# Weight sums of the feed-forward up-projection's seven-product blocks moved from the Vector engine to accumulating DMAs on the Pool queue, with matching sign changes in the activation forms and recombination

A Trainium2 kernel in raw Bass, reviewed for correctness before it was run.

## The reference

~~~python
import jax, jax.numpy as jnp
from jax import lax
import numpy as np
D_MODEL = 1024
BATCH = 1
SEQ = 512
DEPTH = 1
PLE_DIM = 256
SB_HEADS = 8
SB_HEAD_DIM = 64
SB_BLOCK = 128
RET_HEADS = 8
RET_QK_DIM = 64
RET_V_DIM = 128
RET_CHUNK = 128
ROPE_BASE = 10000.0
D_FF = 2816
CONV_WIDTH = 3
EPS = 1e-6
SB_W = SB_HEADS * SB_HEAD_DIM
RET_QK_W = RET_HEADS * RET_QK_DIM
RET_V_W = RET_HEADS * RET_V_DIM
IN_SPLITS = (SB_W, SB_W, SB_W, RET_QK_W, RET_QK_W, RET_V_W, RET_V_W, D_MODEL, D_MODEL)
D_IN = SB_W * 3 + RET_QK_W * 2 + RET_V_W * 2 + D_MODEL * 2
kernel_name = "hybrid_stickbreak_retention_convglu_ple"
def rmsnorm(x, gain):
    xf = x.astype(jnp.float32)
    xf = xf * lax.rsqrt(jnp.mean(xf * xf, axis=-1, keepdims=True) + EPS)
    return (xf * gain.astype(jnp.float32)).astype(x.dtype)
def head_rmsnorm(x, gain):
    xf = x.astype(jnp.float32)
    xf = xf * lax.rsqrt(jnp.mean(xf * xf, axis=-1, keepdims=True) + EPS)
    return (xf * gain.astype(jnp.float32)[None, :, None, :]).astype(x.dtype)
def split_cols(y):
    out = []
    off = 0
    for w in IN_SPLITS:
        out.append(y[..., off:off + w])
        off += w
    return out
def to_heads(t, n_heads):
    b, s, _ = t.shape
    return t.reshape(b, s, n_heads, -1).transpose(0, 2, 1, 3)
def from_heads(t):
    b, h, s, d = t.shape
    return t.transpose(0, 2, 1, 3).reshape(b, s, h * d)
def rotary(x):
    s, d = x.shape[2], x.shape[3]
    half = d // 2
    inv = ROPE_BASE ** (-jnp.arange(half, dtype=jnp.float32) * 2.0 / d)
    ang = jnp.arange(s, dtype=jnp.float32)[:, None] * inv[None, :]
    cos, sin = jnp.cos(ang), jnp.sin(ang)
    xf = x.astype(jnp.float32)
    x1, x2 = xf[..., :half], xf[..., half:]
    return jnp.concatenate([x1 * cos - x2 * sin, x1 * sin + x2 * cos], axis=-1).astype(x.dtype)
def stick_breaking_attention(q, k, v):
    s_len, d = q.shape[2], q.shape[3]
    scale = d ** -0.5
    outs = []
    for i in range(s_len // SB_BLOCK):
        t0 = i * SB_BLOCK
        n_keys = t0 + SB_BLOCK
        qb = q[:, :, t0:t0 + SB_BLOCK]
        kk = k[:, :, :n_keys]
        vv = v[:, :, :n_keys]
        z = jnp.einsum('bhtd,bhsd->bhts', qb, kk).astype(jnp.float32) * scale
        qpos = t0 + jnp.arange(SB_BLOCK)[:, None]
        kpos = jnp.arange(n_keys)[None, :]
        causal = kpos < qpos
        log_one_minus = jnp.where(causal, -jax.nn.softplus(z), 0.0)
        suffix = lax.cumsum(log_one_minus, axis=3, reverse=True) - log_one_minus
        log_a = jax.nn.log_sigmoid(z) + suffix
        a = jnp.where(causal, jnp.exp(log_a), 0.0).astype(v.dtype)
        outs.append(jnp.einsum('bhts,bhsd->bhtd', a, vv))
    return jnp.concatenate(outs, axis=2)
def retention_chunkwise(q, k, v):
    b, h, s_len, dk = q.shape
    dv = v.shape[3]
    c = RET_CHUNK
    n_chunks = s_len // c
    log_gamma = jnp.log1p(-jnp.exp2(-5.0 - jnp.arange(h, dtype=jnp.float32)))
    idx = jnp.arange(c, dtype=jnp.float32)
    diff = idx[:, None] - idx[None, :]
    d_local = jnp.where(diff >= 0.0,
                        jnp.exp(jnp.maximum(diff, 0.0)[None] * log_gamma[:, None, None]), 0.0)
    xi = jnp.exp((idx + 1.0)[None, :] * log_gamma[:, None])
    zeta = jnp.exp((c - 1.0 - idx)[None, :] * log_gamma[:, None])
    g_chunk = jnp.exp(c * log_gamma)
    def chunked(t):
        return jnp.moveaxis(t.reshape(b, h, n_chunks, c, t.shape[3]), 2, 0)
    def step(state, inp):
        qc, kc, vc = inp
        inner = jnp.einsum('bhid,bhjd->bhij', qc, kc) * d_local[None]
        y = (jnp.einsum('bhij,bhje->bhie', inner, vc)
             + jnp.einsum('bhid,bhde->bhie', qc, state) * xi[None, :, :, None])
        new_state = (state * g_chunk[None, :, None, None]
                     + jnp.einsum('bhjd,bhje->bhde', kc * zeta[None, :, :, None], vc))
        return new_state, y
    state0 = jnp.zeros((b, h, dk, dv), jnp.float32)
    _, ys = lax.scan(step, state0, (chunked(q), chunked(k), chunked(v)))
    return jnp.moveaxis(ys, 0, 2).reshape(b, h, s_len, dv).astype(v.dtype)
def causal_depthwise_conv(a, w, bias):
    s_len = a.shape[1]
    padded = jnp.pad(a, ((0, 0), (CONV_WIDTH - 1, 0), (0, 0)))
    out = bias
    for j in range(CONV_WIDTH):
        out = out + w[j] * padded[:, j:j + s_len]
    return out
def hybrid_layer(x, p_i, g_mix, w_in, sb_q_gain, sb_k_gain, ret_norm_gain,
                 w_branch_sb, w_branch_ret, w_out, g_ffn, w_up, conv_w, conv_b,
                 w_down, g_ple, w_ple_gate, w_ple_proj):
    h = rmsnorm(x, g_mix)
    q_sb, k_sb, v_sb, q_r, k_r, v_r, g_r, gate_sb, gate_ret = split_cols(h @ w_in)
    q_sb = head_rmsnorm(to_heads(q_sb, SB_HEADS), sb_q_gain)
    k_sb = head_rmsnorm(to_heads(k_sb, SB_HEADS), sb_k_gain)
    y_sb = from_heads(stick_breaking_attention(q_sb, k_sb, to_heads(v_sb, SB_HEADS)))
    q_r = rotary(to_heads(q_r, RET_HEADS))
    k_r = rotary(to_heads(k_r, RET_HEADS)) * (RET_QK_DIM ** -0.5)
    y_r = retention_chunkwise(q_r, k_r, to_heads(v_r, RET_HEADS))
    y_r = from_heads(head_rmsnorm(y_r, ret_norm_gain)) * jax.nn.silu(g_r)
    merged = (jax.nn.sigmoid(gate_sb) * (y_sb @ w_branch_sb)
              + jax.nn.sigmoid(gate_ret) * (y_r @ w_branch_ret))
    x = x + merged @ w_out
    h = rmsnorm(x, g_ffn)
    up = h @ w_up
    a, u = up[..., :D_FF], up[..., D_FF:]
    a = causal_depthwise_conv(a, conv_w, conv_b)
    x = x + (jax.nn.gelu(a) * u) @ w_down
    gate = jax.nn.sigmoid(rmsnorm(x, g_ple) @ w_ple_gate)
    x = x + gate * (p_i @ w_ple_proj)
    return x
def setup_inputs(seed: int = 0) -> dict:
    key = jax.random.key(seed)
    ks = jax.random.split(key, 20)
    def nrm(k, shape, fan_in):
        return jax.random.normal(k, shape, jnp.float32) * (fan_in ** -0.5)
    def gain(k, shape):
        return 1.0 + 0.1 * jax.random.normal(k, shape, jnp.float32)
    L = DEPTH
    return {
        "x": jax.random.normal(ks[0], (BATCH, SEQ, D_MODEL), jnp.float32),
        "p": jax.random.normal(ks[1], (DEPTH, BATCH, SEQ, PLE_DIM), jnp.float32),
        "g_mix": gain(ks[2], (L, D_MODEL)),
        "w_in": nrm(ks[3], (L, D_MODEL, D_IN), D_MODEL),
        "sb_q_gain": gain(ks[4], (L, SB_HEADS, SB_HEAD_DIM)),
        "sb_k_gain": gain(ks[5], (L, SB_HEADS, SB_HEAD_DIM)),
        "ret_norm_gain": gain(ks[6], (L, RET_HEADS, RET_V_DIM)),
        "w_branch_sb": nrm(ks[7], (L, SB_W, D_MODEL), SB_W),
        "w_branch_ret": nrm(ks[8], (L, RET_V_W, D_MODEL), RET_V_W),
        "w_out": nrm(ks[9], (L, D_MODEL, D_MODEL), D_MODEL),
        "g_ffn": gain(ks[10], (L, D_MODEL)),
        "w_up": nrm(ks[11], (L, D_MODEL, 2 * D_FF), D_MODEL),
        "conv_w": nrm(ks[12], (L, CONV_WIDTH, D_FF), CONV_WIDTH),
        "conv_b": 0.02 * jax.random.normal(ks[13], (L, D_FF), jnp.float32),
        "w_down": nrm(ks[14], (L, D_FF, D_MODEL), D_FF),
        "g_ple": gain(ks[15], (L, D_MODEL)),
        "w_ple_gate": nrm(ks[16], (L, D_MODEL, D_MODEL), D_MODEL),
        "w_ple_proj": nrm(ks[17], (L, PLE_DIM, D_MODEL), PLE_DIM),
    }
def reference(x, p, g_mix, w_in, sb_q_gain, sb_k_gain, ret_norm_gain, w_branch_sb,
              w_branch_ret, w_out, g_ffn, w_up, conv_w, conv_b, w_down, g_ple,
              w_ple_gate, w_ple_proj):
    for i in range(DEPTH):
        x = hybrid_layer(x, p[i], g_mix[i], w_in[i], sb_q_gain[i], sb_k_gain[i],
                         ret_norm_gain[i], w_branch_sb[i], w_branch_ret[i], w_out[i],
                         g_ffn[i], w_up[i], conv_w[i], conv_b[i], w_down[i], g_ple[i],
                         w_ple_gate[i], w_ple_proj[i])
    return x
_drawn_inputs = setup_inputs
def setup_inputs(seed=0):
    import zlib
    import numpy as np
    out = dict(_drawn_inputs(seed))
    spreads = {}
    factors = {'sb_q_gain': 3.773, 'sb_k_gain': 3.613, 'conv_b': 6.035, 'g_ple': 3.797}
    for name, (base, spread) in spreads.items():
        noise = np.random.default_rng([zlib.crc32(name.encode()), seed]).standard_normal(out[name].shape)
        drawn = base * np.exp(spread * noise) if base else spread * noise
        out[name] = __import__('jax').numpy.asarray(drawn.astype(out[name].dtype))
    for name, factor in factors.items():
        out[name] = (out[name] * factor).astype(out[name].dtype)
    return out
~~~

## The kernel before

This version passed the check below.

Parts that the change does not touch are left out, as marked.

~~~python
from contextlib import ExitStack
import concourse.bass as bass
from concourse import mybir
F32 = mybir.dt.float32
F32R = mybir.dt.float32r
I32 = mybir.dt.int32
ALU = mybir.AluOpType
ACT = mybir.ActivationFunctionType
P = 128
SEQ = 512
D = 1024
KD = D // P
NT = SEQ // P
PAIRS = 4
FB = 2816 // P
PB = 256 // P
EPS = 1e-6
RING = 3
SLOTS = 9
RAW_OF = {0: 0, 1: 1, 2: 2, 3: 3, 4: 4}
RAWS = 7
RAW_X = 7
EVACS = 7
# ... lines 24 to 28 left out
DOWN_K = (8, 8, 6)
DOWN_ORDER = [mt for p in range(3) for mt in ((2 * p, 1), (2 * p + 1, 1), (2 * p, 2), (2 * p + 1, 2),
                                              (2 * p, 0), (2 * p + 1, 0))]
DOWN_ORDER += [(6, 1), (7, 1), (6, 2), (6, 0), (7, 0), (7, 2)]
GATE_PAIRS = 5
UP_BLOCKS = (5, 7, 9, 11, 13, 15, 17)
DOWN_I = GATE_PAIRS + len(UP_BLOCKS)
PLE0 = DOWN0 + 3 * KD
PLET0 = DOWN0 + KD
T_H, T_YR, T_YS = 0, 8, 16
T_SBQ, T_SBK, T_SBV = 20, 21, 22
T_RQ, T_RK, T_RV = 23, 24, 25
T_AT = 27
T_YQ = 27
T_SQ = 31
T_FSQ = 30
T_SBE, T_RE = 14, 15
T_X0 = 8
T_M = 20
T_G = 8
T_P = 30
N_TILES = 32
A_X = 0
A_RAW, A_SQ, A_SQY, A_SWAP, A_Y = 0, 2, 3, 4, 5
A_FAC, A_COS, A_G, A_T = 9, 10, 12, 14
A_AT, A_CP = 14, 16
A_YE, A_YX = 16, 14
A_SG = (10, 14, 8)
A_RS, A_ACC, A_CONV, A_C, A_SQR, A_U = 8, 9, 10, 12, 13, 16
A_P = 14
A_S = (12, 5, 13, 6)
A_SNAP = 7
HALF = SEQ // 2
T_FORM = {1: 30, 2: 28, 4: 26}
A_SD = (10, 11, 12, 16)
A_SU = (13, 14, 15, 9)
A_USNAP = 17
T_UFORM = {1: 24, 2: 28, 3: 26, 4: 30}
A_GF = ((14, 17, 15), (9, 17, 13))
T_GFORM = {1: 30, 2: 4, 4: 6}
N_F32 = 18
H_DVE = 4
H_ORDER = (0, 1, 2, 4, 3, 5, 6, 7)
C_ONES, C_BLOCK, C_IDENT, C_NEGU, C_NEG1, C_MASK = range(6)
N_CONST = 6
G_MIX, G_FFN, G_PLE, G_RET, G_SBQ, G_SBK = 0, 8, 16, 24, 32, 36
N_GAIN = 40
def build(nc, xT, pT, w_in, w_a, w_b, w_out, w_up, w_down, w_pg, w_pp, g_mix, g_ffn, g_ple, g_ret, g_sbq, g_sbk,
          conv_w, conv_b, consts, decay, rope, outT):
    with ExitStack() as ctx:
        def sb(name, shape, dt):
            return ctx.enter_context(nc.sbuf_tensor(name, shape, dt))
        def sem(name):
            return ctx.enter_context(nc.semaphore(name))
# ... lines 83 to 100 left out
        bank = [ctx.enter_context(nc.psum_tensor(f"dense{b}", [P, SEQ], F32)) for b in range(3)]
        z = ctx.enter_context(nc.psum_tensor("z", [P, 2, SEQ], F32))
        aty = ctx.enter_context(nc.psum_tensor("aty", [P, 3, SEQ], F32))
# ... lines 104 to 127 left out
        s_zr, s_zd, s_rahi, s_ralo, s_vr, s_yr = (sem("s_zr"), sem("s_zd"), sem("s_rahi"), sem("s_ralo"), sem("s_vr"),
                                                  sem("s_yr"))
        s_yraw, s_ysq, s_ystat, s_yrs = sem("s_yraw"), sem("s_ysq"), sem("s_ystat"), sem("s_yrs")
        s_yqhi, s_yqlo = sem("s_yqhi"), sem("s_yqlo")
        s_silu, s_yn, s_yf, s_yrhi, s_yrlo = sem("s_silu"), sem("s_yn"), sem("s_yf"), sem("s_yrhi"), sem("s_yrlo")
        s_gate, s_sig, s_madd, s_mhi, s_mlo = sem("s_gate"), sem("s_sig"), sem("s_madd"), sem("s_mhi"), sem("s_mlo")
        s_read = sem("s_read")
        s_hsum, s_tsum, s_thi, s_tlo = sem("s_hsum"), sem("s_tsum"), sem("s_thi"), sem("s_tlo")
        s_ssum, s_shi, s_form = sem("s_ssum"), sem("s_shi"), sem("s_form")
        s_usum, s_uthi, s_utlo = sem("s_usum"), sem("s_uthi"), sem("s_utlo")
        s_uwhole = sem("s_uwhole")
        s_usnap, s_ucomb = sem("s_usnap"), sem("s_ucomb")
        s_gsum, s_gthi, s_gtlo, s_dx = sem("s_gsum"), sem("s_gthi"), sem("s_gtlo"), sem("s_dx")
        s_prod, s_snap, s_comb = sem("s_prod"), sem("s_snap"), sem("s_comb")
        s_xt, s_rsq, s_rehi, s_relo, s_acc = sem("s_xt"), sem("s_rsq"), sem("s_rehi"), sem("s_relo"), sem("s_acc")
        s_rst, s_rln, s_rrs = sem("s_rst"), sem("s_rln"), sem("s_rrs")
        s_achi, s_aclo = sem("s_achi"), sem("s_aclo")
        s_w1hi, s_w1lo = sem("s_w1hi"), sem("s_w1lo")
        s_qdup, s_rdup, s_zero = sem("s_qdup"), sem("s_rdup"), sem("s_zero")
        s_fsq, s_fsqlo, s_xvar, s_fvar = sem("s_fsq"), sem("s_fsqlo"), sem("s_xvar"), sem("s_fvar")
        s_halo, s_c0, s_c1, s_c2, s_gelu = sem("s_halo"), sem("s_c0"), sem("s_c1"), sem("s_c2"), sem("s_gelu")
        s_g, s_ghi, s_glo = sem("s_g"), sem("s_ghi"), sem("s_glo")
        s_cw, s_p, s_phi, s_plo = sem("s_cw"), sem("s_p"), sem("s_phi"), sem("s_plo")
        s_pg, s_y, s_out = sem("s_pg"), sem("s_y"), sem("s_out")
        def x_squares(p):
# ... lines 153 to 222 left out
        def in_rows(tiles):
            return tiles.rearrange("p t (u n) -> p t u n", u=2)
        def form(t, n):
            return h_quarter(t, 0, 1) if n == 3 else in_rows(t[:, T_FORM[n]:T_FORM[n] + 2, :])
        def form_raw(n):
            return in_rows({1: fs[:, 2:5:2, :], 2: fs[:, 12:14, :], 3: fs[:, 0:2, :], 4: fs[:, 16:18, :]}[n])
        def weight_form(n, i):
            return fs[:, (A_S if i < GATE_PAIRS else A_SU if i < DOWN_I else A_SD)[n - 1], :].rearrange("p (k n) -> p k n", k=4)
        def g_part(t, row, col, part):
            k0 = T_G + 4 * row + 2 * part
            return t[:, k0:k0 + 2, col * HALF:(col + 1) * HALF]
        def up_next(n):
            return UP_BLOCKS[n + 1] - 1 if n + 1 < len(UP_BLOCKS) else FB - 4
        def up_copy(half):
            return fs[:, A_USNAP, half * HALF:(half + 1) * HALF]
        def two_halves(row):
            return fs[:, row, :].rearrange("p (u n) -> p u n", u=2)
        def down_k(c):
            return DOWN_K[DOWN_ORDER[c - DOWN0][1]]
        def down_banks(p):
            return ((0, 1), (3, 4))[p % 2]
        def down_first(p):
            return DOWN0 + 6 * p + (4 if p < 3 else 3)
        def p1_copy():
            return fs[:, A_SNAP, 0:HALF]
        def p5_copy():
            return fs[:, A_SNAP, HALF:SEQ]
        def region(n):
# ... lines 251 to 261 left out
        def _(sp):
            def load(c, r, src, kt, first=False):
                if not first:
                    sp.wait_ge(s_wlo, c - 2)
                sp.dma_start(w_f[r][:, 0:kt, :], src).then_inc(s_wdma[r], 16)
            def load_x(i):
                sp.dma_start(fs[:, A_X + 2 * i:A_X + 2 * i + 2, :], xT[:, 2 * i:2 * i + 2, :]).then_inc(s_x[i], 16)
# ... lines 269 to 284 left out
            def swap_halves(j, t):
# ... lines 286 to 291 left out
                for b in range(4):
                    sp.dma_start(fs[32 * b:32 * b + 32, a_swap(j, t), :],
                                 fs[32 * (b ^ 1):32 * (b ^ 1) + 32, raw, :]).then_inc((s_swap, s_swapk)[t], 16)
            def double(tile, done):
                for hd in range(2):
                    sp.dma_start(by_head(hd)[other(hd), tile, :].bitcast(F32), by_head(hd)[own(hd), tile, :].bitcast(F32)).then_inc(done, 16)
            def double_rq(j):
                sp.wait_ge(s_rhi, 2 * j + 1)
# ... lines 300 to 382 left out
        @block.gpsimd
        def _(pool):
            pool.wait_ge(s_x[3], 16)
            for col, src, n in ((G_SBQ, g_sbq, 4), (G_SBK, g_sbk, 4), (G_RET, g_ret, 8), (G_FFN, g_ffn, 8),
                                (G_PLE, g_ple, 8)):
                pool.dma_start(gain[:, col:col + n, 0], src).then_inc(s_gain, 16)
            pool.dma_start(cw[:, 0:3, :, 0], conv_w).then_inc(s_cw, 16)
            pool.dma_start(cw[:, 3, :, 0], conv_b).then_inc(s_cw, 16)
            pool.wait_ge(s_xrs, 1)
            pool.wait_ge(s_hd, H_DVE)
            for n in H_ORDER[H_DVE:]:
                if n == H_ORDER[H_DVE + 2]:
                    pool.wait_ge(s_f, 2)
                x = fs[:, A_X + n, :]
                nc.gpsimd.tensor_tensor(x, x, fs[:, A_RS, :], ALU.mult).then_inc(s_hf, 1)
        @block.tensor
        def _(pe):
            mm = nc.tensor.matmul
            def split3(out, w1, w0, x1, x0, start, stop, skip=False):
                mm(out, w1, x1, start=start, stop=False, skip_group_check=skip)
                mm(out, w1, x0, start=False, stop=False, skip_group_check=skip)
                return mm(out, w0, x1, start=False, stop=stop, skip_group_check=skip)
            def chunk(c, r, b, kt, tile0, hooks=None, k_first=0, last=True, before=None, halved=False, used=1):
                if halved:
                    pe.wait_ge(s_w1lo, 1)
                else:
                    pe.wait_ge(s_wlo, c + 1)
                out = bank[b][:, :]
                for k in range(kt):
# ... lines 412 to 415 left out
                    if k == kt - 1:
                        ins.then_inc(s_used, used)
                    if hooks and k in hooks:
                        hooks[k]()
            def stat(w, src, done):
                return mm(misc, cst[:, w, :], fs[:, src, :], start=True, stop=True).then_inc(done, 1)
            def stat_qk(j, t, free):
                pe.wait_ge(s_sqlo, 2 * j + t - 1)
# ... lines 424 to 536 left out
            def r_v(j, hooks, before):
                c = SLOTS * j + 7
                pe.wait_ge(s_wlo, c + 2)
                for step in range(2 * KD):
# ... lines 541 to 549 left out
                    if step == 2 * KD - 1:
                        ins.then_inc(s_used, 2)
                    if step in hooks:
                        hooks[step]()
# ... lines 554 to 557 left out
            def free_bank(j, s):
                if s in (1, 2):
                    pe.wait_ge(s_raw_done, RAWS * j + s - 2)
                else:
                    pe.wait_ge(s_evac, EVACS * j + max(s - 2, 0))
            def front(j, prev, first_chunk, tail=False):
                def at(f, *a):
# ... lines 565 to 618 left out
            def branch_a(c, r, b, **kw):
                chunk(c, r, b, 4, T_YS, **kw)
            def branch_b(c, r, b, before=None):
                chunk(c, r, b, KD, T_YR, before=before)
            def moving_h(row, col):
                return lambda t, k: quarter(t, row, col)[:, k, :]
            def moving_form(n):
                if n == 3:
                    return moving_h(0, 1)
                return lambda t, k: t[:, T_FORM[n] + k // 2, (k % 2) * HALF:(k % 2 + 1) * HALF]
            def product(out, r, k0, moving, start):
                for k in range(4):
                    ins = split3(out, w_hi[r][:, k0 + k, :], w_lo[r][:, k0 + k, :], moving(hi, k), moving(lo, k),
# ... lines 632 to 646 left out
            for m in range(2, KD - 1):
                i, c = m - 2, MERGE0 + 4 * (m - 1)
                r1, r2, r3 = c % RING, (c + 1) % RING, (c + 2) % RING
                pe.wait_ge(s_gate, 2 * m + 2)
                pe.wait_ge(s_form, 5 * i + 1)
                product(region(1), r1, 0, moving_h(0, 0), True)
                pe.wait_ge(s_form, 5 * i + 2)
                pe.wait_ge(s_tlo, 1)
                product(region(2), r2, 0, moving_form(1), True)
                pe.wait_ge(s_snap, 2 * i + 1)
                product(region(1), r1, 4, moving_h(1, 0), False)
                pe.wait_ge(s_form, 5 * i + 3)
                pe.wait_ge(s_tlo, 2)
                product(region(3), r3, 4, moving_form(2), True)
                pe.wait_ge(s_form, 5 * i + 4)
                pe.wait_ge(s_snap, 2 * i + 2)
                product(region(2), r1, 0, moving_h(1, 1), False)
                pe.wait_ge(s_wlo, c + 2)
                pe.wait_ge(s_tlo, 3)
                product(region(4), r2, 4, moving_form(4), True)
                pe.wait_ge(s_form, 5 * i + 5)
                pe.wait_ge(s_tlo, 4)
                pe.wait_ge(s_comb, 5 * i + 1)
# ... lines 670 to 698 left out
            def up_block(n):
                i, c = GATE_PAIRS + n, UP0 + 2 * UP_BLOCKS[n]
                r1, r2, r3 = c % RING, (c + 1) % RING, (c + 2) % RING
                pe.wait_ge(s_form, 5 * i + 1)
                product(region(1), r1, 0, moving_h(0, 0), True)
                pe.wait_ge(s_form, 5 * i + 2)
                pe.wait_ge(s_utlo, 8)
                product(region(2), r2, 0, moving_uform(1), True)
                pe.wait_ge(s_usnap, 2 * n + 1)
                product(region(1), r1, 4, moving_h(1, 0), False)
                pe.wait_ge(s_form, 5 * i + 3)
                product(region(3), r3, 0, moving_uform(2), True)
                pe.wait_ge(s_form, 5 * i + 4)
                pe.wait_ge(s_usnap, 2 * n + 2)
                product(region(2), r1, 0, moving_h(1, 1), False)
# ... lines 714 to 798 left out
        def _(act):
            def run(out, src, func, done, **kw):
                return nc.scalar.activation(out, src, func, **kw).then_inc(done, 1)
            def ln_exp_tables():
                nc.scalar.preload_act_table_set("natural_log_exp_and_others")
# ... lines 804 to 806 left out
            def high(third, r, kt=8, first=False):
                act.wait_ge(s_wdma[r], 16 * (third + 1))
                if not first:
                    act.wait_ge(s_used, 3 * third + r - 2)
                nc.scalar.copy(w_hi[r][:, 0:kt, :], w_f[r][:, 0:kt, :]).then_inc(s_whi, 1)
            def raw_square(p):
                if p == 3:
# ... lines 814 to 816 left out
            def first_square_of(t):
                act.wait_ge(s_used, t + 1)
                run(hi[:, T_FSQ + t, :], bank[t][:, :], ACT.Square, s_fsq)
                run(first_square(t), bank[t][:, :], ACT.Square, s_fsq)
            act.wait_ge(s_gmix, 16)
            for k in range(KD):
# ... lines 823 to 826 left out
                run(hi[:, T_X0 + k, :], fs[:, A_X + k, :], ACT.Identity, s_xhi, scale=gain[:, G_MIX + k, :])
            act.wait_ge(s_wdma[1], 16)
            nc.scalar.copy(w_hi[1][:, 0:4, :], w_f[1][:, 0:4, :]).then_inc(s_w1hi, 1)
            nc.scalar.copy(w_hi[1][:, 4:8, :], w_f[1][:, 4:8, :]).then_inc(s_whi, 1)
            raw_square(0)
            raw_square(1)
# ... lines 833 to 836 left out
            def evac(j, s):
                act.wait_ge(s_used, SLOTS * j + s + 1)
                if s in RAW_OF:
                    n = RAW_OF[s]
# ... lines 841 to 888 left out
            def zero_half(tile):
                act.wait_ge(s_used, RAW_X)
                for hd in range(2):
                    run(by_head(hd)[other(hd), tile, :], fs[other(hd), A_COS, :], ACT.Identity, s_zero, scale=0.0)
# ... lines 893 to 897 left out
            def high_rv(j, half):
                act.wait_ge(s_used, SLOTS * j + 9)
                nc.scalar.copy(rv_rows(hi, half), rv_bank(half)).then_inc(s_vhi, 1)
            def high_y(j):
# ... lines 902 to 1067 left out
            def raw_gate(n):
                act.wait_ge(s_used, GATE0 + n + 1)
                nc.scalar.copy(fs[:, A_SG[n // 2] + n % 2, :], bank[n % 3][:, :]).then_inc(s_gate, 1)
            high_rv(last, 0)
# ... lines 1072 to 1091 left out
            high(MERGE0 // 3, 0)
            def high_form(n, done):
                act.wait_ge(s_tsum, done)
                nc.scalar.copy(form(hi, n), form_raw(n)).then_inc(s_thi, 1)
            act.wait_ge(s_ystat, PAIRS)
            high_form(1, 1)
            high_y(last)
            for m in range(2):
                act.wait_ge(s_gate, 2 * m + 2)
                g = fs[:, A_SG[m]:A_SG[m] + 2, :]
                run(g, g, ACT.Sigmoid, s_sig)
            high(MERGE0 // 3, 1)
            def high_merged(m, ring):
                act.wait_ge(s_madd, m + 1)
                nc.scalar.copy(hi[:, T_M + m, :], fs[:, A_SG[ring], :]).then_inc(s_mhi, 1)
            def high_weight_form(i, n, count, r, k0):
                act.wait_ge(s_ssum, 4 * i + count)
                nc.scalar.copy(w_hi[r][:, k0:k0 + 4, :], weight_form(n, i)).then_inc(s_shi, 1)
            def high_last_quarter(c):
                r = c % RING
                act.wait_ge(s_wdma[r], 16 * (c // RING + 1))
                act.wait_ge(s_used, c - 1)
                nc.scalar.copy(w_hi[r][:, 4:8, :], w_f[r][:, 4:8, :]).then_inc(s_whi, 1)
            def high_behind(c, product, kt):
                act.wait_ge(s_wdma[c % RING], 16 * (c // RING + 1))
                act.wait_ge(s_prod, product)
                nc.scalar.copy(w_hi[c % RING][:, 0:kt, :], w_f[c % RING][:, 0:kt, :]).then_inc(s_whi, 1)
            def first_forms(i, c):
                act.wait_ge(s_used, c - 1)
                high_weight_form(i, 1, 1, (c + 1) % RING, 0)
                high_last_quarter(c + 1)
            def plain_gate(t):
                act.wait_ge(s_used, MERGE0 + t + 1)
                run(fs[:, A_SG[2] + t, :], bank[t][:, :], ACT.Sigmoid, s_gate)
            high(MERGE0 // 3, 2, 4)
# ... lines 1127 to 1135 left out
            for m in range(2, KD - 1):
                i, c = m - 2, MERGE0 + 4 * (m - 1)
                r1, r2, r3 = c % RING, (c + 1) % RING, (c + 2) % RING
                act.wait_ge(s_used, c)
                high_weight_form(i, 2, 3, r3, 4)
                act.wait_ge(s_prod, 7 * i + 1)
# ... lines 1142 to 1194 left out
            def conv(f):
                act.wait_ge(s_read, read(UP0 + 2 * f))
                run(fs[:, A_C, :], fs_flat[:, A_CONV * SEQ + 2:A_CONV * SEQ + 2 + SEQ], ACT.Identity, s_c0,
                    scale=cw[:, 2, f, :], bias=cw[:, 3, f, :])
# ... lines 1199 to 1223 left out
            def up_ahead(c):
                high(c // RING, c % RING)
            def up_step(f, forms=None, behind=None):
                c = UP0 + 2 * f
                high_g(f - 1)
                up_ahead(c + 3)
                if forms:
                    forms()
                conv(f)
                if behind:
                    behind()
                if f < FB - 1:
                    up_ahead(c + 4)
                gelu(f)
            def up_entry(n):
                f, c = UP_BLOCKS[n] - 1, UP0 + 2 * UP_BLOCKS[n]
                i, r1, r2, r3 = GATE_PAIRS + n, c % RING, (c + 1) % RING, (c + 2) % RING
                high_g(f - 1)
                first_forms(i, c)
                act.wait_ge(s_used, c)
                high_weight_form(i, 2, 3, r3, 0)
                act.wait_ge(s_prod, 7 * i + 1)
                nc.scalar.copy(up_copy(0), region(1)).then_inc(s_usnap, 1)
                high_weight_form(i, 4, 4, r1, 0)
                act.wait_ge(s_prod, 7 * i + 2)
                nc.scalar.copy(up_copy(1), region(2)).then_inc(s_usnap, 1)
                high_weight_form(i, 3, 2, r2, 0)
                conv(f)
            def up_block(n):
                i, f, c = GATE_PAIRS + n, UP_BLOCKS[n], UP0 + 2 * UP_BLOCKS[n]
                high_behind(c + 2, 7 * i + 4, 8)
                gelu(f - 1)
                high_behind(c + 3, 7 * i + 5, 8)
                high_g(f - 1)
                conv(f)
                high_behind(c + 4, 7 * i + 7, 8)
                gelu(f)
            def up_round(n):
                up_entry(n)
                up_block(n)
                for f in range(UP_BLOCKS[n] + 1, up_next(n)):
                    up_step(f)
            def high_uform(n, part, row, done):
                act.wait_ge(s_usum, done)
                nc.scalar.copy(hi[:, T_UFORM[n] + part, :], fs[:, row, :]).then_inc(s_uthi, 1)
            def first_wholes():
                act.wait_ge(s_aclo, 1)
                whole_h(9, 0, 0, 1)
            def second_wholes():
                act.wait_ge(s_utlo, 1)
                whole_h(14, 1, 0, 0)
                act.wait_ge(s_utlo, 2)
                whole_h(17, 1, 1, 1)
            up_step(1, first_wholes)
# ... lines 1278 to 1285 left out
            high_uform(2, 1, 17, 7)
            act.wait_ge(s_utlo, 4)
            whole_h(9, 1, 0, 1)
            up_step(3, None, lambda: high_uform(4, 1, 9, 8))
# ... lines 1290 to 1306 left out
            down_ahead(DOWN0 + 3)
            act.wait_ge(s_used, DOWN0)
            for n, at in ((2, 0), (4, 2)):
                for part in range(2):
                    act.wait_ge(s_gsum, 8 * part + (6 if n == 2 else 8))
                    nc.scalar.copy(hi[:, T_GFORM[n] + part, :], fs[:, A_GF[part][at], :]).then_inc(s_gthi, 1)
            def down_weights(p):
# ... lines 1314 to 1316 left out
                first_forms(i, c)
                act.wait_ge(s_used, c)
                high_weight_form(i, 2, 3, r3, 0)
                act.wait_ge(s_prod, 7 * i + 1)
# ... lines 1321 to 1365 left out
        def _(dve):
            def tt(out, a, b, op, done):
                return nc.vector.tensor_tensor(out, a, b, op).then_inc(done, 1)
            def stt(out, a, scalar, b, op0, op1, done):
                return nc.vector.scalar_tensor_tensor(out=out, in0=a, scalar=scalar, in1=b, op0=op0,
                                                      op1=op1).then_inc(done, 1)
            def low(third, r, kt=8):
                dve.wait_ge(s_whi, 3 * third + r + 1)
# ... lines 1374 to 1419 left out
            def scaled_gain():
                dve.wait_ge(s_gain, 16 * 5)
                g8 = gain[:, G_SBQ:G_SBQ + PAIRS, 0]
                nc.vector.tensor_scalar(g8, g8, 0.125, None, ALU.mult).then_inc(s_cr, 1)
            def zero_column():
                dve.wait_ge(s_xacc, 4)
# ... lines 1426 to 1430 left out
            def evac_x(s):
                dve.wait_ge(s_used, s + 1)
                if s in RAW_OF:
                    if s == 2:
# ... lines 1435 to 1499 left out
            def low_rot(j, t):
                dve.wait_ge(s_rhi, 2 * j + t + 1)
                if t == 0 and isinstance(j, int):
                    dve.wait_ge(s_used, RAW_X)
                stacked_low(A_RAW + (3 + t) % 2, T_RQ + t, T_RE if t == 0 else None)
            def low_v(j):
# ... lines 1506 to 1539 left out
            def sb_weights(j, g):
# ... lines 1541 to 1545 left out
                def scan(hd, to, width, last):
                    skip = 1 if to == 0 else 0
                    nc.vector.tensor_tensor_scan(fs[:, A_CP + hd, to + skip:to + width],
                                                 z[:, hd, last - skip:last - width:-1],
                                                 mrev[:, skip:width], 0.0, ALU.mult, ALU.max).then_inc(s_scan, 1)
                for hd in range(2):
                    if g == 1:
# ... lines 1553 to 1696 left out
            low((GATE0 + 4) // 3, 1, 4)
            def whole(rows, row, col):
                tt(rows, h_quarter(hi, row, col), h_quarter(lo, row, col), ALU.add, s_hsum)
            def form_sum(n, a, b, h_done, t_done):
# ... lines 1701 to 1703 left out
                tt(form_raw(n), a, b, ALU.subtract, s_tsum)
            def low_form(n, done):
                dve.wait_ge(s_thi, done)
                tt(form(lo, n), form_raw(n), form(hi, n), ALU.subtract, s_tlo)
            h11 = in_rows(fs[:, 8:10, :])
# ... lines 1709 to 1720 left out
                r = c % RING
                dve.wait_ge(s_whi, c + 1)
                tt(w_lo[r][:, :, :], w_f[r][:, :, :], w_hi[r][:, :, :], ALU.subtract, s_form)
            def weight_sums(i, c):
                r1, r2 = c % RING, (c + 1) % RING
                a11, a12 = w_f[r1][:, 0:4, :], w_f[r1][:, 4:8, :]
                a21, a22 = w_f[r2][:, 0:4, :], w_f[r2][:, 4:8, :]
                dve.wait_ge(s_wdma[r2], 16 * ((c + 1) // RING + 1))
                if i:
                    dve.wait_ge(s_form, 5 * i)
                tt(weight_form(1, i), a21, a22, ALU.add, s_ssum)
                tt(weight_form(3, i), a11, a21, ALU.subtract, s_ssum)
                dve.wait_ge(s_ssum, 4 * i + 1)
                tt(weight_form(2, i), weight_form(1, i), a11, ALU.subtract, s_ssum)
                dve.wait_ge(s_ssum, 4 * i + 3)
                tt(weight_form(4, i), a12, weight_form(2, i), ALU.subtract, s_ssum)
            def low_weight_form(i, n, count, r, k0):
                dve.wait_ge(s_shi, 4 * i + count)
                tt(w_lo[r][:, k0:k0 + 4, :], weight_form(n, i), w_hi[r][:, k0:k0 + 4, :], ALU.subtract, s_form)
            def low_last_quarter(c):
                r = c % RING
                dve.wait_ge(s_whi, c + 1)
                nc.vector.tensor_tensor(w_lo[r][:, 4:8, :], w_f[r][:, 4:8, :], w_hi[r][:, 4:8, :],
                                        ALU.subtract).then_inc(s_wlo, 2)
            low(MERGE0 // 3, 0)
            low_y(last)
            low_form(1, 1)
            dve.wait_ge(s_yf, PAIRS)
            form_sum(2, h11, form_raw(1), 3, 2)
            def branch(m, t, used, b, ring):
                g = fs[:, A_SG[ring] + t, :]
                dve.wait_ge(s_used, used)
                tt(g, bank[b][:, :], g, ALU.mult, s_read)
            def merge(m, ring):
# ... lines 1755 to 1828 left out
            def residual(n, phase, col, used, b):
                x = fs[:, A_X + n, :]
                dve.wait_ge(s_used, used)
                tt(x, x, bank[b][:, :], ALU.add, s_read)
                at = KD * phase + n + 1
# ... lines 1834 to 1857 left out
            def gate_path(f, b):
                dve.wait_ge(s_used, UP0 + 2 * f + 1)
                tt(a_pad[:, 2:], bank[b][:, :], rs, ALU.mult, s_read)
            def convolve(f):
# ... lines 1862 to 1865 left out
            def value_path(f, b):
                u = fs[:, A_U, :]
                dve.wait_ge(s_used, UP0 + 2 * f + 2)
                tt(u, bank[b][:, :], rs, ALU.mult, s_read)
            def gated(f):
                u = fs[:, A_U, :]
                dve.wait_ge(s_gelu, f + 1)
                dve.wait_ge(s_read, read(UP0 + 1 + 2 * f))
                tt(u, u, cv, ALU.mult, s_g)
            def low_g(f):
# ... lines 1876 to 1880 left out
            low_acc(1)
            nc.vector.memset(a_pad[:, 0:2], 0.0).then_inc(s_halo, 1)
            dve.wait_ge(s_halo, 1)
            low((UP0 + 3) // 3, (UP0 + 3) % 3)
            dve.wait_ge(s_rrs, 1)
            gate_path(0, UP0 % 3)
            convolve(0)
            def second_sum(n):
                i = GATE_PAIRS + n
                dve.wait_ge(s_prod, 7 * i + 4)
                dve.wait_ge(s_usnap, 2 * n + 1)
                dve.wait_ge(s_c2, UP_BLOCKS[n])
                tt(a_pad[:, 2 + HALF:], region(3), up_copy(0), ALU.add, s_ucomb)
            def gate_block(n):
                i = GATE_PAIRS + n
                dve.wait_ge(s_prod, 7 * i + 3)
                tt(a_pad[:, 2:2 + HALF], region(1), rs[:, 0:HALF], ALU.mult, s_ucomb)
                dve.wait_ge(s_prod, 7 * i + 5)
                dve.wait_ge(s_ucomb, 6 * n + 1)
                tt(a_pad[:, 2 + HALF:], region(2), a_pad[:, 2 + HALF:], ALU.add, s_ucomb)
                dve.wait_ge(s_ucomb, 6 * n + 3)
                tt(a_pad[:, 2 + HALF:], a_pad[:, 2 + HALF:], rs[:, HALF:SEQ], ALU.mult, s_read)
            def value_block(n):
                i, f = GATE_PAIRS + n, UP_BLOCKS[n]
                u = fs[:, A_U, :]
                dve.wait_ge(s_prod, 7 * i + 7)
                tt(u[:, 0:HALF], region(3), up_copy(0), ALU.add, s_ucomb)
                dve.wait_ge(s_usnap, 2 * n + 2)
                dve.wait_ge(s_ucomb, 6 * n + 4)
                tt(u[:, HALF:SEQ], u[:, 0:HALF], up_copy(1), ALU.add, s_ucomb)
                dve.wait_ge(s_ucomb, 6 * n + 5)
                tt(u[:, 0:HALF], region(4), u[:, 0:HALF], ALU.add, s_ucomb)
                dve.wait_ge(s_ucomb, 6 * n + 6)
                tt(u, u, rs, ALU.mult, s_read)
            def up_ahead(c):
                low(c // RING, c % RING)
            def value(f):
                if f in UP_BLOCKS:
                    value_block(UP_BLOCKS.index(f))
                else:
                    value_path(f, (UP0 + 1 + 2 * f) % 3)
            def up_step(f, between=None, behind=None):
                c = UP0 + 2 * f
                up_ahead(c + 2)
# ... lines 1925 to 1928 left out
                low_g(f - 1)
                up_ahead(c + 3)
                gate_path(f, c % 3)
                if behind:
                    behind()
                convolve(f)
            def up_entry(n):
                f, c = UP_BLOCKS[n] - 1, UP0 + 2 * UP_BLOCKS[n]
                i, r1, r2, r3 = GATE_PAIRS + n, c % RING, (c + 1) % RING, (c + 2) % RING
                low_first_weights(c)
                value(f - 1)
                gated(f - 1)
                weight_sums(i, c)
                low_g(f - 1)
                low_weight_form(i, 1, 1, r2, 0)
                low_last_quarter(c + 1)
                low_weight_form(i, 2, 2, r3, 0)
                low_weight_form(i, 4, 3, r1, 0)
                gate_path(f, (c - 2) % 3)
                low_weight_form(i, 3, 4, r2, 0)
                convolve(f)
            def up_block(n):
                f, c = UP_BLOCKS[n], UP0 + 2 * UP_BLOCKS[n]
                value(f - 1)
                second_sum(n)
                up_ahead(c + 2)
                gated(f - 1)
                gate_block(n)
                low_g(f - 1)
                up_ahead(c + 3)
                convolve(f)
            def up_round(n):
                up_entry(n)
                up_block(n)
                for f in range(UP_BLOCKS[n] + 1, up_next(n)):
                    up_step(f)
            def h_form(row, x, y, wholes, done):
                if wholes:
                    dve.wait_ge(s_uwhole, wholes)
                if done:
                    dve.wait_ge(s_usum, done)
                tt(fs[:, row, :], fs[:, x, :], fs[:, y, :], ALU.subtract, s_usum)
            def low_uform(n, part, row, done):
                dve.wait_ge(s_uthi, done)
                tt(lo[:, T_UFORM[n] + part, :], fs[:, row, :], hi[:, T_UFORM[n] + part, :], ALU.subtract, s_utlo)
            def whole_g(row, h_row, col, part):
                tt(two_halves(row), g_part(hi, h_row, col, part), g_part(lo, h_row, col, part), ALU.add, s_gsum)
            def g_difference(row, x, y, done):
                dve.wait_ge(s_gsum, done)
                tt(fs[:, row, :], fs[:, x, :], fs[:, y, :], ALU.subtract, s_gsum)
            def first_forms_of_h():
                h_form(14, 17, 14, 3, 0)
                h_form(17, 15, 17, 0, 1)
                h_form(15, 15, 14, 0, 2)
            def second_lows():
                low_uform(1, 0, 14, 1)
                low_uform(3, 0, 17, 2)
            def third_lows():
                low_uform(2, 0, 15, 3)
                low_uform(1, 1, 9, 4)
            def fourth_lows():
                low_uform(4, 0, 14, 5)
                low_uform(3, 1, 13, 6)
            up_step(1, first_forms_of_h, lambda: h_form(9, 13, 9, 5, 0))
            up_step(2, second_lows, third_lows)
            h_form(14, 14, 15, 6, 0)
            h_form(13, 17, 13, 7, 0)
            h_form(17, 17, 9, 0, 6)
            up_step(3, fourth_lows, lambda: h_form(9, 9, 17, 8, 0))
            low_uform(2, 1, 17, 7)
            low_uform(4, 1, 9, 8)
            dve.wait_ge(s_utlo, 8)
            for n in range(len(UP_BLOCKS)):
                up_round(n)
            for part in range(2):
                a, b, e = A_GF[part]
                base = 8 * part
                def first_wholes():
                    dve.wait_ge(s_glo, UP_BLOCKS[-1])
                    whole_g(a, 0, 0, part)
                    if part:
# ... lines 2010 to 2040 left out
            dve.wait_ge(s_glo, FB)
            def x_first(p, half, prod, done):
                i, m = DOWN_I + p, 2 * p
                x = fs[:, A_X + m, half * HALF:(half + 1) * HALF]
                dve.wait_ge(s_prod, 7 * i + prod)
                if done:
                    dve.wait_ge(s_dx, 4 * p + done)
                tt(x, region(1), x, ALU.add, s_dx)
            def both(t):
# ... lines 2050 to 2079 left out
            def down_weights(p):
                i, c = DOWN_I + p, down_first(p)
                r1, r2, r3 = c % RING, (c + 1) % RING, (c + 2) % RING
                dve.wait_ge(s_wdma[r1], 16 * (c // RING + 1))
                weight_sums(i, c)
                low_first_weights(c)
# ... lines 2086 to 2112 left out
            rest(6)
            dve.wait_ge(s_used, PLE0)
            x_bank(3, 1)
            dve.wait_ge(s_phi, 1)
# ... lines 2117 to 2121 left out
            def ple_gate(m):
                at = ple_place(m)[0]
                dve.wait_ge(s_used, PLE0 + at + 1)
                if 1 <= m < KD - 1:
                    dve.wait_ge(s_y, m)
                tt(ple_gate_row(m), bank[(PLET0 + at) % 3][:, :], rs, ALU.mult, s_read)
            def ple_out(m):
                at = ple_place(m)[1]
                x, t = fs[:, A_X + m, :], ple_gate_row(m)
                dve.wait_ge(s_pg, m + 1)
                dve.wait_ge(s_used, PLE0 + at + 1)
                tt(t, bank[(PLET0 + at) % 3][:, :], t, ALU.mult, s_read)
                dve.wait_ge(s_read, read(PLET0 + at))
# ... lines 2135 to 2182 left out
def kernel(**inputs):
# ... lines 2184 to 2212 left out
    for name, value in laid.items():
        value = np.ascontiguousarray(value)
        arrays[f"in_{name}"] = value
        args.append(nc.dram_tensor(f"in_{name}", value.shape, mybir.dt.from_np(value.dtype), kind="ExternalInput").ap())
    args.append(nc.dram_tensor("out_t", (KD, P, SEQ), F32, kind="ExternalOutput").ap())
# ... lines 2218 to 2221 left out
~~~

## The change

Each up block computes a 2x2 block product with seven products in place of eight, and the Vector engine used to build all four weight combinations. This version has the Pool queue build three of them with add-accumulating DMAs from the DRAM weights: `a21+a22` in place in `w_f`, `a11+a21+a22` in row 14 and `a11+a21` in row 15. Because such a DMA can only add, the signs of two activation forms and of the recombination are changed so that every weight form is a plain sum. The Vector engine keeps one addition per block, and `s_ssum` is recounted through `sums_before`.

~~~diff
--- before.py
+++ after.py
@@ -136,8 +136,9 @@
         s_ssum, s_shi, s_form = sem("s_ssum"), sem("s_shi"), sem("s_form")
         s_usum, s_uthi, s_utlo = sem("s_usum"), sem("s_uthi"), sem("s_utlo")
         s_uwhole = sem("s_uwhole")
         s_usnap, s_ucomb = sem("s_usnap"), sem("s_ucomb")
+        s_sum1, s_sum2, s_sum3 = sem("s_sum1"), sem("s_sum2"), sem("s_sum3")
         s_gsum, s_gthi, s_gtlo, s_dx = sem("s_gsum"), sem("s_gthi"), sem("s_gtlo"), sem("s_dx")
         s_prod, s_snap, s_comb = sem("s_prod"), sem("s_snap"), sem("s_comb")
         s_xt, s_rsq, s_rehi, s_relo, s_acc = sem("s_xt"), sem("s_rsq"), sem("s_rehi"), sem("s_relo"), sem("s_acc")
         s_rst, s_rln, s_rrs = sem("s_rst"), sem("s_rln"), sem("s_rrs")
@@ -234,8 +235,13 @@
         def up_next(n):
             return UP_BLOCKS[n + 1] - 1 if n + 1 < len(UP_BLOCKS) else FB - 4
         def up_copy(half):
             return fs[:, A_USNAP, half * HALF:(half + 1) * HALF]
+        def sums_before(i):
+            ups = len(UP_BLOCKS)
+            return 4 * min(i, GATE_PAIRS) + min(max(i - GATE_PAIRS, 0), ups) + 4 * max(i - DOWN_I, 0)
+        def up_source(n, i, r2):
+            return w_f[r2][:, 0:4, :] if n == 1 else weight_form(n, i)
         def two_halves(row):
             return fs[:, row, :].rearrange("p (u n) -> p u n", u=2)
         def down_k(c):
             return DOWN_K[DOWN_ORDER[c - DOWN0][1]]
@@ -394,8 +400,28 @@
                 if n == H_ORDER[H_DVE + 2]:
                     pool.wait_ge(s_f, 2)
                 x = fs[:, A_X + n, :]
                 nc.gpsimd.tensor_tensor(x, x, fs[:, A_RS, :], ALU.mult).then_inc(s_hf, 1)
+            def up_sums(n):
+                i, u = GATE_PAIRS + n, 2 * UP_BLOCKS[n]
+                c = UP0 + u
+                whole, sum2, sum3 = w_f[(c + 1) % RING], weight_form(2, i), weight_form(3, i)
+                a11, a21, a22 = w_up[u, :, 0:4, :], w_up[u + 1, :, 0:4, :], w_up[u + 1, :, 4:8, :]
+                if n == 0:
+                    pool.wait_ge(s_utlo, 8)
+                pool.wait_ge(s_form, 5 * i)
+                pool.dma_start(sum2, a11).then_inc(s_sum2, 16)
+                pool.dma_start(sum3, a11).then_inc(s_sum3, 16)
+                pool.wait_ge(s_sum2, 48 * n + 16)
+                pool.dma_start(sum2, a21, accum_op=ALU.add).then_inc(s_sum2, 16)
+                pool.wait_ge(s_wdma[(c + 1) % RING], 16 * ((c + 1) // RING + 1))
+                pool.dma_start(whole[:, 0:4, :], a22, accum_op=ALU.add).then_inc(s_sum1, 16)
+                pool.wait_ge(s_sum3, 32 * n + 16)
+                pool.dma_start(sum3, a21, accum_op=ALU.add).then_inc(s_sum3, 16)
+                pool.wait_ge(s_sum2, 48 * n + 32)
+                pool.dma_start(sum2, a22, accum_op=ALU.add).then_inc(s_sum2, 16)
+            for n in range(len(UP_BLOCKS)):
+                up_sums(n)
         @block.tensor
         def _(pe):
             mm = nc.tensor.matmul
             def split3(out, w1, w0, x1, x0, start, stop, skip=False):
@@ -1104,10 +1130,13 @@
             def high_merged(m, ring):
                 act.wait_ge(s_madd, m + 1)
                 nc.scalar.copy(hi[:, T_M + m, :], fs[:, A_SG[ring], :]).then_inc(s_mhi, 1)
             def high_weight_form(i, n, count, r, k0):
-                act.wait_ge(s_ssum, 4 * i + count)
+                act.wait_ge(s_ssum, sums_before(i) + count)
                 nc.scalar.copy(w_hi[r][:, k0:k0 + 4, :], weight_form(n, i)).then_inc(s_shi, 1)
+            def high_sum(n, form, r):
+                act.wait_ge((s_sum1, s_sum2, s_sum3)[form - 1], 16 * (1, 3, 2)[form - 1] * (n + 1))
+                nc.scalar.copy(w_hi[r][:, 0:4, :], up_source(form, GATE_PAIRS + n, r)).then_inc(s_shi, 1)
             def high_last_quarter(c):
                 r = c % RING
                 act.wait_ge(s_wdma[r], 16 * (c // RING + 1))
                 act.wait_ge(s_used, c - 1)
@@ -1238,17 +1267,19 @@
             def up_entry(n):
                 f, c = UP_BLOCKS[n] - 1, UP0 + 2 * UP_BLOCKS[n]
                 i, r1, r2, r3 = GATE_PAIRS + n, c % RING, (c + 1) % RING, (c + 2) % RING
                 high_g(f - 1)
-                first_forms(i, c)
+                act.wait_ge(s_used, c - 1)
+                high_sum(n, 1, r2)
+                high_last_quarter(c + 1)
                 act.wait_ge(s_used, c)
-                high_weight_form(i, 2, 3, r3, 0)
+                high_sum(n, 2, r3)
                 act.wait_ge(s_prod, 7 * i + 1)
                 nc.scalar.copy(up_copy(0), region(1)).then_inc(s_usnap, 1)
-                high_weight_form(i, 4, 4, r1, 0)
+                high_weight_form(i, 4, 1, r1, 0)
                 act.wait_ge(s_prod, 7 * i + 2)
                 nc.scalar.copy(up_copy(1), region(2)).then_inc(s_usnap, 1)
-                high_weight_form(i, 3, 2, r2, 0)
+                high_sum(n, 3, r2)
                 conv(f)
             def up_block(n):
                 i, f, c = GATE_PAIRS + n, UP_BLOCKS[n], UP0 + 2 * UP_BLOCKS[n]
                 high_behind(c + 2, 7 * i + 4, 8)
@@ -1729,15 +1760,20 @@
                 if i:
                     dve.wait_ge(s_form, 5 * i)
                 tt(weight_form(1, i), a21, a22, ALU.add, s_ssum)
                 tt(weight_form(3, i), a11, a21, ALU.subtract, s_ssum)
-                dve.wait_ge(s_ssum, 4 * i + 1)
+                dve.wait_ge(s_ssum, sums_before(i) + 1)
                 tt(weight_form(2, i), weight_form(1, i), a11, ALU.subtract, s_ssum)
-                dve.wait_ge(s_ssum, 4 * i + 3)
+                dve.wait_ge(s_ssum, sums_before(i) + 3)
                 tt(weight_form(4, i), a12, weight_form(2, i), ALU.subtract, s_ssum)
-            def low_weight_form(i, n, count, r, k0):
+            def low_weight_form(i, n, count, r, k0, source=None):
                 dve.wait_ge(s_shi, 4 * i + count)
-                tt(w_lo[r][:, k0:k0 + 4, :], weight_form(n, i), w_hi[r][:, k0:k0 + 4, :], ALU.subtract, s_form)
+                whole = weight_form(n, i) if source is None else source
+                tt(w_lo[r][:, k0:k0 + 4, :], whole, w_hi[r][:, k0:k0 + 4, :], ALU.subtract, s_form)
+            def up_sum(n, c):
+                i, r1 = GATE_PAIRS + n, c % RING
+                dve.wait_ge(s_sum2, 48 * (n + 1))
+                tt(weight_form(4, i), w_f[r1][:, 4:8, :], weight_form(2, i), ALU.add, s_ssum)
             def low_last_quarter(c):
                 r = c % RING
                 dve.wait_ge(s_whi, c + 1)
                 nc.vector.tensor_tensor(w_lo[r][:, 4:8, :], w_f[r][:, 4:8, :], w_hi[r][:, 4:8, :],
@@ -1889,9 +1925,9 @@
                 i = GATE_PAIRS + n
                 dve.wait_ge(s_prod, 7 * i + 4)
                 dve.wait_ge(s_usnap, 2 * n + 1)
                 dve.wait_ge(s_c2, UP_BLOCKS[n])
-                tt(a_pad[:, 2 + HALF:], region(3), up_copy(0), ALU.add, s_ucomb)
+                tt(a_pad[:, 2 + HALF:], up_copy(0), region(3), ALU.subtract, s_ucomb)
             def gate_block(n):
                 i = GATE_PAIRS + n
                 dve.wait_ge(s_prod, 7 * i + 3)
                 tt(a_pad[:, 2:2 + HALF], region(1), rs[:, 0:HALF], ALU.mult, s_ucomb)
@@ -1903,12 +1939,12 @@
             def value_block(n):
                 i, f = GATE_PAIRS + n, UP_BLOCKS[n]
                 u = fs[:, A_U, :]
                 dve.wait_ge(s_prod, 7 * i + 7)
-                tt(u[:, 0:HALF], region(3), up_copy(0), ALU.add, s_ucomb)
+                tt(u[:, 0:HALF], region(3), up_copy(0), ALU.subtract, s_ucomb)
                 dve.wait_ge(s_usnap, 2 * n + 2)
                 dve.wait_ge(s_ucomb, 6 * n + 4)
-                tt(u[:, HALF:SEQ], u[:, 0:HALF], up_copy(1), ALU.add, s_ucomb)
+                tt(u[:, HALF:SEQ], u[:, 0:HALF], up_copy(1), ALU.subtract, s_ucomb)
                 dve.wait_ge(s_ucomb, 6 * n + 5)
                 tt(u[:, 0:HALF], region(4), u[:, 0:HALF], ALU.add, s_ucomb)
                 dve.wait_ge(s_ucomb, 6 * n + 6)
                 tt(u, u, rs, ALU.mult, s_read)
@@ -1937,11 +1973,11 @@
                 i, r1, r2, r3 = GATE_PAIRS + n, c % RING, (c + 1) % RING, (c + 2) % RING
                 low_first_weights(c)
                 value(f - 1)
                 gated(f - 1)
-                weight_sums(i, c)
                 low_g(f - 1)
-                low_weight_form(i, 1, 1, r2, 0)
+                low_weight_form(i, 1, 1, r2, 0, up_source(1, i, r2))
+                up_sum(n, c)
                 low_last_quarter(c + 1)
                 low_weight_form(i, 2, 2, r3, 0)
                 low_weight_form(i, 4, 3, r1, 0)
                 gate_path(f, (c - 2) % 3)
@@ -1961,14 +1997,14 @@
                 up_entry(n)
                 up_block(n)
                 for f in range(UP_BLOCKS[n] + 1, up_next(n)):
                     up_step(f)
-            def h_form(row, x, y, wholes, done):
+            def h_form(row, x, y, wholes, done, op=ALU.subtract):
                 if wholes:
                     dve.wait_ge(s_uwhole, wholes)
                 if done:
                     dve.wait_ge(s_usum, done)
-                tt(fs[:, row, :], fs[:, x, :], fs[:, y, :], ALU.subtract, s_usum)
+                tt(fs[:, row, :], fs[:, x, :], fs[:, y, :], op, s_usum)
             def low_uform(n, part, row, done):
                 dve.wait_ge(s_uthi, done)
                 tt(lo[:, T_UFORM[n] + part, :], fs[:, row, :], hi[:, T_UFORM[n] + part, :], ALU.subtract, s_utlo)
             def whole_g(row, h_row, col, part):
@@ -1976,11 +2012,11 @@
             def g_difference(row, x, y, done):
                 dve.wait_ge(s_gsum, done)
                 tt(fs[:, row, :], fs[:, x, :], fs[:, y, :], ALU.subtract, s_gsum)
             def first_forms_of_h():
-                h_form(14, 17, 14, 3, 0)
-                h_form(17, 15, 17, 0, 1)
-                h_form(15, 15, 14, 0, 2)
+                h_form(14, 14, 17, 3, 0)
+                h_form(17, 17, 15, 0, 1)
+                h_form(15, 15, 14, 0, 2, ALU.add)
             def second_lows():
                 low_uform(1, 0, 14, 1)
                 low_uform(3, 0, 17, 2)
             def third_lows():
@@ -1988,13 +2024,13 @@
                 low_uform(1, 1, 9, 4)
             def fourth_lows():
                 low_uform(4, 0, 14, 5)
                 low_uform(3, 1, 13, 6)
-            up_step(1, first_forms_of_h, lambda: h_form(9, 13, 9, 5, 0))
+            up_step(1, first_forms_of_h, lambda: h_form(9, 9, 13, 5, 0))
             up_step(2, second_lows, third_lows)
             h_form(14, 14, 15, 6, 0)
-            h_form(13, 17, 13, 7, 0)
-            h_form(17, 17, 9, 0, 6)
+            h_form(13, 13, 17, 7, 0)
+            h_form(17, 17, 9, 0, 6, ALU.add)
             up_step(3, fourth_lows, lambda: h_form(9, 9, 17, 8, 0))
             low_uform(2, 1, 17, 7)
             low_uform(4, 1, 9, 8)
             dve.wait_ge(s_utlo, 8)
~~~

## The check

The check is the build for the chip, then a run in the instruction-level simulator with its race detector on. The run must end, and the outputs must be finite and agree with the reference within bounds. The ways it can end:

A. it passes
B. a data race: two accesses to the same memory (SBUF, PSUM or DRAM) that nothing orders, a PSUM bank conflict among them
C. a semaphore race: a wait that different increments can meet, or an increment or clear that is not ordered with a wait and can change what the wait sees
D. deadlock or hang: instructions wait on each other for ever, whether the build finds the cycle, the simulator stops, or the run times out
E. NaN or inf turns up in an output or on the way
F. wrong values: finite, but they differ from the reference by more than the check allows
G. a read of memory that was never written or still holds another tile's data, or an access out of bounds
H. the build refuses the kernel: no space, an operand or instruction that the hardware rules do not allow, or a check of the builder such as low-precision accumulation
I. the chip stops the program with an error

## The review, before the run

**Algebra, the first risk.** Let s = a21+a22.
- The weight forms are now S1=s, S2=a11+s, S3=a11+a21 and S4=a12+S2.
- The `h_form` lines give T1=b11-b12, T3=b12-b22, T2=b22+T1 and T4=b21-T2. Both parts agree: rows 14/17/15 for part 0, rows 9/13/17 for part 1.
- c12 is `region(2)` + (P1-P6) = s·T1 + (a12+a11+s)·b22 + a11·b11 - (a11+s)·T2. This reduces to a11·b12 + a12·b22, as required.
- U = P6+P7-P1 = a22·T2 + a21·b11. Adding a22·(b21-T2) gives c21. Subtracting s·T1 gives a21·b12 + a22·b22 = c22.
- The three flipped subtractions in `second_sum` and `value_block` match this. The forms have the same size as before, so rounding should not grow.

**Row 14 (`sum2`).** Three DMAs share `s_sum2`, but the waits at 48n+16 and 48n+32 leave only one in flight. The Trainium skill's DMA page says an accumulate must wait for the earlier DMA's semaphore on the same bytes; these do. Readers wait for 48(n+1), both in `high_sum` and in `up_sum`.

**Row 15 (`sum3`).** The pattern is the same with 32n+16. The reader waits for 32(n+1).

**Reuse of rows 14, 15 and 9.**
- `pool.wait_ge(s_form, 5 * i)` covers all five Vector lows of the previous block. Each form low follows the ACT copy through `s_shi`, and that copy follows the DMA count.
- The gate pairs leave `s_form` at 25, which is right for i=5.
- For n=0, `s_utlo` 8 follows every reader of the activation forms in these rows.
- `up_sum` writes row 9 after `s_sum2` 48(n+1), which carries the `s_form` wait with it.
- Later use of rows 14 and 15 by `A_GF` stands behind `dve.wait_ge(s_glo, UP_BLOCKS[-1])`, which covers the Vector lows.

**In-place sum in `w_f[r2][:, 0:4, :]`, the place deserving the least trust.**
- The accumulate waits for chunk c+1's `s_wdma` count, so it follows the load.
- No one needs the untouched a21 there. `high_last_quarter` and `low_last_quarter` touch only 4:8, and the other forms fetch a21 from DRAM.
- ACT waits `s_sum1` 16(n+1), and the low follows `s_shi` 4i+1.
- The load of c+4 waits `s_wlo` c+2. That is raised by `low_last_quarter(c + 1)`, after the form-1 low on the same engine.
- `up_sum` reads `w_f[r1][:, 4:8, :]` before that same increment, so the load of c+3 cannot overtake it. The previous version relied on the same in-order release.

**Counts.**
- `sums_before` gives 20+n for up blocks and 27+4p for down blocks. `up_sum` adds one, and `high_weight_form(i, 4, 1, ...)` waits for 20+n+1.
- `s_shi` order on ACT is forms 1, 2, 4, 3; the Vector waits are 1, 2, 3, 4 in that order.
- `s_form` still gains five per block: the first weights plus four lows.

**Deadlock.** Pool needs the previous block's lows, at n=0 also `s_utlo` 8, and the load of c+1, which needs `s_wlo` c-1 from earlier Vector work. ACT form 1 needs Pool. `up_sum` needs Pool and precedes the Vector wait on form 2. ACT form 4 needs `up_sum`, which is already behind it. No cycle appears. `low_g(f - 1)` still follows `gated(f - 1)`.

**Activation-form hazards.** The `s_usum` order is unchanged. ACT refills row 9 only after `high_uform(2, 1, 17, 7)`, hence after the add that reads T1 from it.

**Operands.** The Trainium skill's DMA page allows accumulate only from GpSimd, and these are Pool DMAs. Source and destination are both [128,4,128], with 2 KiB runs per partition. The reversed subtraction still has one PSUM input.

**Residual doubts.** The `w_up` load lines are not shown, so the interleaved index `u`, `u + 1` is inferred from c-UP0. A left-out use of `s_ssum` with the old 4·i count, or a tight semaphore pool with three more names, would also matter.

A 0.86, B 0.04, C 0.02, D 0.02, E 0.005, F 0.03, G 0.005, H 0.015, I 0.005.

Forecast: A.

## The result

The version passed the check. It also gave the right result on a Trainium2 chip.

## Why

The version passed the check and gave the right result on the chip. The explanations below come from the printed lines. No run with any of them left out is shown, so every slip named here is "not run".

**Accumulating DMAs into rows 14 and 15.** Row 14 gets three DMAs per block: a plain copy of `a11`, then accumulates of `a21` and `a22`. Pool waits for `48 * n + 16` and `48 * n + 32` between them, so only one is in flight on that row. Row 15 gets two, split by `32 * n + 16`. The Trainium skill, page "DMA: Bandwidth & Descriptors", says an accumulate reads its destination and writes it later, with nothing holding the bytes between. Without one of these waits, an addition could be lost.

**Reuse of the rows.** `pool.wait_ge(s_form, 5 * i)` covers the five increments of the block before. The form-2 and form-3 lows on the Vector engine follow ACT's copies through `s_shi`. The form-4 low follows `up_sum`, through `s_ssum` and ACT. So every reader of the old rows is covered. At n = 0 that wait asks for 25, which the gate pairs alone supply. It therefore says nothing about the activation forms still held in rows 14 and 15. `pool.wait_ge(s_utlo, 8)` covers those, and dropping it would let the first copies overwrite them.

**The in-place sum in `w_f[r2]`.** The accumulate waits for the load of c+1 on `s_wdma`. `high_sum` waits for `s_sum1`, and the Vector low follows through `s_shi`. The load of c+4 into the slot waits for `s_wlo` c+2, raised by `low_last_quarter(c + 1)`, which stands after that low. The accumulate destroys `a21` in SBUF. Rows 14 and 15 are safe because they take `a21` from `w_up[u + 1, :, 0:4, :]` in DRAM. Taking it from `w_f` after the accumulate would have put `a22` into S3 and given wrong values.

**The recount of `s_ssum`.** An up block now adds one instead of four. `sums_before` gives 20 at i = 5, 21 at i = 6 and 27 at i = 12. Had `high_weight_form` kept `4 * i + count` while the call passed 1, block n = 0 would still have worked, since 4·5+1 is 21. At n = 1 ACT would wait for 25 while two blocks of `up_sum` bring only 22. On the Vector engine `up_sum` stands before `low_weight_form(i, 4, 3, r1, 0)`, which would wait for ACT's third `s_shi`. ACT would wait for a count that comes only from later blocks, so both would stop.

**Signs.** With S1 = a21+a22, S2 = a11+S1, S3 = a11+a21 and S4 = a12+S2, forms that fit are T1 = b11-b12, T2 = b22+T1, T3 = b12-b22 and T4 = b21-T2. Both sets of `h_form` calls give this. The recombination then needs P1-P6, P6+P7-P1 and a subtraction of `up_copy(1)`, as the three changed lines have it. One sign left behind would give finite wrong values. The in-place order also holds: row 17 serves as b12 for row 14 before it becomes T3, and `done` counts 1 and 2 guard it.

**Not settled.** The load lines, the layout of `w_up` and the order of the last products are left out. The margin to the bounds and the gain in time are not shown.

## On a chip

An accumulating DMA on silicon can lose an addition to another access of the same bytes, which the skill's page on DMA engines reports for trn2. Here the right result on a Trainium2 chip speaks for the waits in `up_sums` in that run; that every interleaving of the DMAs is safe rests on the code's waits.

## The review in hindsight

The forecast of A was right. The deciding step was the treatment of the in-place sum: "The accumulate waits for chunk c+1's `s_wdma` count, so it follows the load", then the walk from `s_sum1` through `s_shi` to `s_wlo` c+2. That covers a slot which both the load on the SP queue and the accumulate on the Pool queue write. The signs were worked out to the end instead of being taken from the pattern of the diff, which closed F as far as the printed lines go.

The counts were given as numbers, 20+n and 27+4p. The review did not add that the old formula agrees at n = 0 and first departs at n = 1, which is why checking one trip would not have been enough.

It credited `s_form` with covering "all five Vector lows" but did not say there how `up_sum`, which it had named as a reader of row 14 and which raises only `s_ssum`, is ordered before the row's reuse. That reader is covered through ACT's form 4 and its low, a short missing link and not an error. The doubt about the `w_up` index rested on left-out lines and was rightly kept small.

## What to carry to other kernels

When sums move from an engine to accumulating DMAs, check that each accumulate waits for the full count of the DMA before it on the same bytes, since the skill's DMA page says nothing holds those bytes in between. When one phase of a kernel starts to raise a shared semaphore fewer times, recount every later wait on it, over at least two trips, because the old and new formulas may agree on the first. When a sum is formed in place, list every other user of the original operand and see where each reads it. When only addition is available, carry the sign change through both factor sets and the recombination with the algebra written out.
